# A change to a kernel

A Trainium2 kernel in raw Bass. Each change is traced through the code before it is run; then its result is given, and at the end why.

## The inputs

From the reference program:

~~~python
D_MODEL = 1024
BATCH = 1
SEQ = 128
DEPTH = 1
DEC_BATCH = 1
DEC_SEQ = 512
PAST_LEN = 128
GRID_W = 64
Q_BLOCK = 128
ROPE_THETA = 10000.0
LN_EPS = 1e-5
A_HEADS = 8
A_HEAD_DIM = 64
A_V_DIM = 2 * A_HEAD_DIM
B_HEADS = 16
B_KV_HEADS = 4
B_HEAD_DIM = 64
A_QK_W = A_HEADS * 2 * A_HEAD_DIM
A_V_W = A_HEADS * A_V_DIM
B_Q_W = B_HEADS * B_HEAD_DIM
B_KV_W = B_KV_HEADS * B_HEAD_DIM
IN_SPLITS = (A_QK_W, A_QK_W, A_V_W, B_Q_W, B_KV_W, B_KV_W, D_MODEL, D_MODEL)
IN_W = sum(IN_SPLITS)
IN_OFFSETS = [sum(IN_SPLITS[:i + 1]) for i in range(len(IN_SPLITS) - 1)]
N_GROUPS = 4
EXPERTS_PER_GROUP = 4
N_EXPERTS = N_GROUPS * EXPERTS_PER_GROUP
TOP_K_FINE = 2
EXPERT_FF = 512
DEEPNORM_ALPHA = (2 * DEPTH) ** 0.25
DEEPNORM_BETA = (8 * DEPTH) ** -0.25
kernel_name = "hybrid_diffattn_gqa_hiermoe_prefix_ctx_step"
~~~

The reference program's inputs, by name, type and shape:

~~~text
x_prompt: float32 [1, 128, 1024]
x_sample: float32 [1, 512, 1024]
cache_a_k: float32 [1, 1, 128, 8, 2, 64]
cache_a_v: float32 [1, 1, 128, 8, 128]
cache_b_k: float32 [1, 1, 128, 4, 64]
cache_b_v: float32 [1, 1, 128, 4, 64]
c: float32 [1, 1024]
c_ctx: float32 [1024]
w_ada: float32 [1, 1024, 6144]
b_ada: float32 [1, 6144]
w_in: float32 [1, 1024, 6656]
lambda_q1: float32 [1, 64]
lambda_k1: float32 [1, 64]
lambda_q2: float32 [1, 64]
lambda_k2: float32 [1, 64]
a_subln_g: float32 [1, 128]
b_q_g: float32 [1, 64]
b_k_g: float32 [1, 64]
w_br_a: float32 [1, 1024, 1024]
w_br_b: float32 [1, 1024, 1024]
w_o: float32 [1, 1024, 1024]
ln1_g: float32 [1, 1024]
ln1_b: float32 [1, 1024]
w_coarse: float32 [1, 1024, 4]
b_coarse: float32 [1, 4]
w_fine: float32 [1, 1024, 16]
b_fine: float32 [1, 16]
w_gate_up: float32 [1, 16, 1024, 1024]
w_down: float32 [1, 16, 512, 1024]
ln2_g: float32 [1, 1024]
ln2_b: float32 [1, 1024]
~~~

## The kernel

This version passes the check below. Parts that the changes do not touch are left out, as marked.

~~~python
import math
from contextlib import ExitStack
import numpy as np
import concourse.bass as bass
from concourse import mybir
F32 = mybir.dt.float32
F32R = mybir.dt.float32r
I32 = mybir.dt.int32
U32 = mybir.dt.uint32
ACT = mybir.ActivationFunctionType
ALU = mybir.AluOpType
AX = mybir.AxisListType
P = 128
D = 1024
KD = D // P
N_LAT = 512
N_CTX = 128
TL = N_LAT // P
NT = TL + 1
PROMPT = TL
GRID_W = 64
HD = 64
# ... lines 23 to 26 left out
NE = 16
NG = 4
EPG = NE // NG
FF = 512
KF = FF // P
EPS = 1e-5
ALPHA = 2 ** 0.25
SCALE = HD ** -0.5
LAMBDA_INIT = 0.8 - 0.6 * math.exp(0.0)
CW = 512
NC_CH = 4
N_ADA = 6 * D // CW
NKEY = N_LAT + N_CTX
KCOL = NKEY + P
RSQRT_MAGIC = 0x5F3759DF
ROOT_SCALES = [-2 ** (-13 / 27), 2 ** (-4 / 9), -2 ** (-1 / 3)]
ROOT_MAGIC = RSQRT_MAGIC - round(13 / 27 * 2 ** 23) - 2 ** 31
MAPS_A = 2 * A_HEADS
PAIRS = 2 * P * NT
OVER = (PAIRS - NE) // P
TILES = NE + OVER
MORE = TILES - NE
# ... lines 49 to 55 stand in the diff
    link(dve.tensor_scalar(y.bitcast(I32), shifted, -1.0, float(RSQRT_MAGIC), ALU.mult, ALU.add))
    for _ in range(3):
        link(dve.tensor_tensor(half, y, y, ALU.mult))
        link(dve.scalar_tensor_tensor(half, half, -0.5, v, ALU.mult, ALU.mult))
        link(dve.scalar_tensor_tensor(y, half, 1.5, y, ALU.add, ALU.mult))
def rsqrt_column(dve, link, y, v, t, shifted):
    link(dve.tensor_scalar(shifted, v.bitcast(I32), 1, None, ALU.logical_shift_right))
    link(dve.tensor_scalar(y.bitcast(I32), shifted, -1.0, float(ROOT_MAGIC), ALU.mult, ALU.add))
    for a in ROOT_SCALES:
        link(dve.scalar_tensor_tensor(t, y, v, y, ALU.mult, ALU.mult))
        link(dve.scalar_tensor_tensor(y, t, 3 * a * a, y, ALU.subtract, ALU.mult))
def chain(eng, sem):
    count = [0]
    def link(ins):
        count[0] += 1
        ins.then_inc(sem, 1)
        eng.wait_ge(sem, count[0])
    return link
def over(ap, n, shape):
    return ap.unsqueeze(n).to_broadcast(shape)
def hybrid_step(nc, t):
    with ExitStack() as ctx:
        def sb(name, shape, dt=F32, stack=ctx):
            return stack.enter_context(nc.sbuf_tensor(name, shape, dt))
        def sem(name):
            return ctx.enter_context(nc.semaphore(name))
        def dram(name, shape, dt=F32):
            return nc.dram_tensor(name, shape, dt, kind="Internal").ap()
        pair = [ctx.enter_context(nc.psum_tensor(f"psum_pair{i}", [P, 2 * CW], F32)) for i in range(4)]
        q_scr = dram("q_transposed", (MAPS_A + B_HEADS, P, NT * P))
        k_scr = dram("k_transposed", (MAPS_A + B_KV, P, KCOL))
        va_scr = dram("values_a", (P, NT, D))
        vb_scr = dram("values_b", (P, NT, B_KV * HD))
        gate_scr = dram("gate_tanh", (NT, P, 2 * D))
# ... lines 90 to 96 stand in the diff
        pick_cols = sb("pick_cols", [P, 2])
        pick_rows = sb("pick_rows", [N_ADA, N_ADA, 2])
        cond = sb("cond", [P, KD, 2])
        cond_t = sb("cond_tanh", [P, KD, 2])
        mod_t = sb("mod_transposed", [P, 2 * KD, 2])
        lam_s = sb("lambda_sums", [P, 2])
        lam_e = sb("lambda_exps", [P, 2])
        nlam = sb("minus_lambda", [P, 1])
        w_raw = sb("w_raw", [P, NC_CH, 2, CW])
        w_parts = [sb("w_parts0", [P, 2, NC_CH, 2, CW], F32R)]
        sx = ExitStack()
        ada_early = sb("ada_raw_early", [P, 2, NC_CH, 2, CW], F32, sx)
        sx.close()
        w_parts.append(sb("w_parts1", [P, 2, NC_CH, 2, CW], F32R))
        raw_in = [sem(f"w_raw_in{c}") for c in range(NC_CH)]
        hi_done = sem("w_hi_done")
        lo_done = sem("w_lo_done")
        const_in = sem("const_in")
        lam_in_s = sem("lambda_in")
# ... lines 116 to 170 left out
        def bank(n):
            return pair[(n % 4) // 2][:, (n % 2) * CW:(n % 2 + 1) * CW]
        def turned(n):
            return pair[2 + n % 2]
# ... lines 175 to 180 left out
        for i, (kind, b, ci, tt) in enumerate(units):
# ... lines 182 to 227 left out
        s3a = ExitStack()
        bundles = [(0, h) for h in range(A_HEADS)] + [(1, g) for g in range(B_KV)]
        sr = ExitStack()
        ada_ring = sb("ada_raw", [P, NC_CH, 2, CW], F32, sr)
        sr.close()
# ... lines 233 to 236 left out
        s12 = ExitStack()
# ... lines 238 to 248 left out
        s1 = ExitStack()
# ... lines 250 to 257 left out
        s1.close()
        s2 = ExitStack()
# ... lines 260 to 273 left out
        s2.close()
        s12.close()
        s3 = ExitStack()
# ... lines 277 to 288 left out
        s3.close()
        s3a.close()
# ... lines 291 to 313 left out
        def spair(m):
            return pair[m % 2]
        def obank(j):
            return pair[3][:, (j % 2) * CW:(j % 2) * CW + P]
# ... lines 318 to 321 left out
        def copy_turned(eng, copy, j):
# ... lines 323 to 327 left out
            copy(dst, pair[2][:, 0:w]).then_inc(pt_full[j % 2], 1)
# ... lines 329 to 333 left out
            eng.dma_start(qtb[s][:, 0:nq].bitcast(F32), q_scr[mq:mq + nq].rearrange("m p q -> p m q")).then_inc(done, 16)
            for g in range(2):
                for part in range(2):
                    eng.dma_start(ktb[s][HD * part:HD * part + HD, 0:nk, g].bitcast(F32),
                                  k_scr[mk:mk + nk, HD * g:HD * g + HD].rearrange("m p q -> p m q")).then_inc(done, 16)
        def load_v(eng, bi, done):
            kind, h = bundles[bi]
            s, w = bi % 2, HD if kind else P
            eng.dma_start(vb[s][:, 0:NT, 0:w], (vb_scr if kind else va_scr)[:, :, w * h:w * h + w]).then_inc(done, 16)
            eng.dma_start(vb[s][:, NT, 0:w], t["cache_b_v"][0, 0, :, h] if kind else t["cache_a_v"][0, 0, :, h]).then_inc(done, 16)
        s4 = ExitStack()
        sw = ExitStack()
        raw_b = sb("w_raw_b", [P, NC_CH, 2, CW], F32, sw)
        raw_c = sb("w_raw_c", [P, NC_CH, 2, CW], F32, sw)
        x1_b = sb("x1_rows_b", [P, 2, D], F32, sw)
        sw.close()
        ot_hi = [sb("oA_turned_hi", [P, KD, NT * P], F32R, s4)]
        ot_lo = [sb("oA_turned_lo", [P, KD, NT * P], F32R, s4)]
# ... lines 352 to 360 stand in the diff
        ctl = sb("control", [P, 1 + TILES], I32, s4)
        st4 = sb("row_stats", [P, 12], F32, s4)
        mv4 = sb("row_mean_var", [P, 2], F32, s4)
        va4 = sb("row_var", [P, 1], F32, s4)
        rs4 = sb("row_rstd", [P, 1], F32, s4)
        hf4 = sb("row_root_step", [P, 1], F32, s4)
        sh4 = sb("row_shift", [P, 1], I32, s4)
        before = sb("earlier_tokens", [P, P], F32, s4)
        ones = sb("ones", [P, P], F32, s4)
        tab = sb("tables", [P, TAB_W], F32, s4)
        s4a = ExitStack()
        ot_hi.append(sb("oB_turned_hi", [P, KD, NT * P], F32R, s4a))
        ot_lo.append(sb("oB_turned_lo", [P, KD, NT * P], F32R, s4a))
        OS = 3
        oin = sb("o_rows", [P, OS, D], F32, s4a)
        gin = sb("gate_rows", [P, 2, CW], F32, s4a)
        sqb = sb("o_squares", [P, D], F32, s4a)
        gated = sb("gated_b", [P, CW], F32, s4a)
# ... lines 379 to 383 left out
        s4a.close()
        s4b = ExitStack()
# ... lines 386 to 390 left out
        w_rt = sb("router_weights", [P, KD, NG + NE], F32, s4b)
        b_rt = sb("router_bias", [P, NG + NE], F32, s4b)
        s4b.close()
        s7 = ExitStack()
# ... lines 395 to 404 left out
        s7.close()
        s5 = ExitStack()
        mc = sb("coarse_max", [P, NT], F32, s5)
        oh_g = sb("group_pick", [P, NT, NG], F32, s5)
        ex = sb("exp_args", [P, NT, NG + 1], F32, s5)
        ee = sb("exps", [P, NT, NG + 1], F32, s5)
        prod = sb("route_products", [P, NT, NG, EPG], F32, s5)
        fs = sb("fine_logits", [P, NT, EPG], F32, s5)
        m1 = sb("fine_max", [P, NT], F32, s5)
        m2 = sb("fine_second", [P, NT], F32, s5)
        pk = [sb(f"fine_pick{i}", [P, NT, EPG], F32, s5) for i in range(2)]
        pri = sb("pick_priority", [P, NT], F32, s5)
        choice = [sb(f"expert_pick{i}", [P, NT, NG, EPG], F32, s5) for i in range(2)]
        mask = sb("expert_mask", [P, NT, NE], F32, s5)
        den = sb("weight_denom", [P, NT], F32, s5)
        posn = sb("positions", [P, NT + 1, NE], F32, s5)
        sofar = sb("counts_so_far", [P, NE], F32, s5)
        nov = sb("over_tiles", [P, NE], F32, s5)
        tri = sb("over_products", [P, NE, NE], F32, s5)
        ovc = sb("over_cumulated", [P, NE], F32, s5)
        v2 = sb("over_base", [P, NE], F32, s5)
        slotf = sb("slot_numbers", [P, NT, 2], F32, s5)
        cf = sb("control_f", [P, 1 + TILES], F32, s5)
        cle = sb("over_compare", [P, MORE, NE], F32, s5)
# ... lines 429 to 434 stand in the diff
        xt_lo = sb("expert_in_lo", [P, KD, P], F32R, s6)
        th = sb("gate_tanh_rows", [P, FF], F32, s6)
        ac = sb("expert_hidden", [P, FF], F32, s6)
        at_hi = sb("hidden_hi", [P, KF, P], F32R, s6)
        at_lo = sb("hidden_lo", [P, KF, P], F32R, s6)
        yo = sb("expert_out_rows", [P, D], F32, s6)
        x1_c = sb("x1_rows_c", [P, D], F32, s6)
        s6.close()
        exp_in = sem("route_exp_in")
        exp_out = sem("route_exp_out")
        ones_done = sem("ones_done")
# ... lines 446 to 456 stand in the diff
        pool_turn = sem("gpsimd_turns")
        xs_in = sem("expert_in")
        x_turned = sem("expert_in_turned")
        xh_done = sem("expert_in_hi_done")
        xl_done = sem("expert_in_split")
        moe_used = sem("moe_chunks_used")
        raw_b_in = [sem(f"w_raw_b_in{c}") for c in range(NC_CH)]
        raw_c_in = [sem(f"w_raw_c_in{c}") for c in range(NC_CH)]
        th_done = sem("gate_tanh_done")
        silu_done = sem("silu_done")
        hid_done = sem("hidden_done")
        aturned = sem("hidden_turned")
        ah_done = sem("hidden_hi_done")
        al_done = sem("hidden_split")
        y_copied = sem("expert_out_copied")
        y_st = sem("expert_out_stored")
        y_free = sem("expert_out_free")
        s7_in = sem("gate2_in")
# ... lines 475 to 488 left out
        def landing(place, c):
            return ((w_raw, raw_in, NB), (raw_b, raw_b_in, 0), (raw_c, raw_c_in, 0))[place][0][:, c]
        def landed(place, turn, c):
            done, earlier = ((raw_in, NB), (raw_b_in, 0), (raw_c_in, 0))[place]
            return done[c], 16 * (earlier + turn + 1)
        def expert_hi(place, c):
            return hi_c[:, c] if place == 2 else w_parts[1 - place][:, 0, c]
        def expert_lo(place, c):
            return lo_c[:, c] if place == 2 else w_parts[1 - place][:, 1, c]
        def used(q):
            return NC_CH * q + OFF
# ... lines 500 to 511 left out
        def middle_tiles(eng):
            return eng.value_load(ctl[0:1, 0:1], min_val=NE - 2, max_val=TILES - 2)
        s4.close()
# ... lines 515 to 537 left out
        for tt in range(NT + 2):
# ... lines 539 to 553 left out
        def _(sp):
# ... lines 555 to 633 left out
            def expert_in(block, tile, r):
                q, place, _ = block
                e = sp.value_load(ctl[0:1, bass.ds(1 + tile, 1)], min_val=0, max_val=NE - 1)
                for c in range(NC_CH):
                    sp.wait_ge(lo_done, NC_CH * (NB + q - 3) + c + 1)
                    sp.dma_start(landing(place, c), expert_chunk(bass.ds(e, 1), r, c).rearrange("p o k n -> p (o k) n")).then_inc(
                        landed(place, 0, c)[0], 16)
# ... lines 641 to 655 left out
        def _(act):
# ... lines 657 to 799 left out
            act.activation(ee[:], ex[:], ACT.Exp).then_inc(exp_out, 1)
            for sm in (xh_done, th_done, ah_done, y_copied):
                act.nop().then_inc(sm, OFF)
            def split_hi_moe(block):
                q, place, turn = block
                for c in range(NC_CH):
                    act.wait_ge(*landed(place, turn, c))
                    if not (isinstance(q, int) and q < 3):
                        act.wait_ge(moe_used, used(q - 3) + c + 1)
                    act.copy(expert_hi(place, c), landing(place, c)).then_inc(hi_done, 1)
            def round_x(tile):
                act.wait_ge(x_turned, tile + 1 + OFF)
                act.copy(xt_hi[:].rearrange("p k q -> p (k q)"), pair[1][:]).then_inc(xh_done, 1)
            def gate_tanh(tile, q):
                act.wait_ge(moe_used, used(q + 1))
                act.wait_ge(hid_done, tile + OFF)
                act.activation(th[:], pair[0][:, 0:FF], ACT.Tanh, scale=0.5).then_inc(th_done, 1)
            def take_out(tile, q):
                act.wait_ge(moe_used, used(q + 1))
                act.wait_ge(y_free, tile + OFF)
                act.activation(yo[:], pair[3][:], ACT.Copy, scale=out_now[:, 2:3].bitcast(F32)).then_inc(y_copied, 1)
            def round_hidden(tile):
                act.wait_ge(aturned, tile + 1 + OFF)
                act.activation(at_hi[:].rearrange("p k q -> p (k q)"), pair[2][:, 0:FF], ACT.Copy,
# ... lines 824 to 864 left out
        def _(dve):
# ... lines 866 to 880 left out
            def rope(x, nh, tt, free):
# ... lines 882 to 885 left out
                dve.tensor_tensor(rt[:, 0:w].rearrange("p (m d) -> p m d", m=nh), xs,
                                  over(cosd[:, tt], 1, [P, nh, HD]), ALU.mult)
                dve.tensor_tensor(uv[:, :, :, 0], xv[:, :, :, 1], over(nsin[:, tt], 1, [P, nh, HD // 2]), ALU.mult)
                last = dve.tensor_tensor(uv[:, :, :, 1], xv[:, :, :, 0], over(sind[:, tt], 1, [P, nh, HD // 2]),
                                         ALU.mult)
                if free is None:
                    link(last)
                else:
                    sm, val = free
                    last.then_inc(sm, 1)
                    dve.wait_ge(sm, val)
                link(dve.tensor_tensor(rr[:, 0:w], rt[:, 0:w], ru[:, 0:w], ALU.add))
            def post(i):
# ... lines 899 to 925 left out
                elif kind in ("bq", "bkv"):
# ... lines 927 to 937 left out
                    dve.tensor_tensor(qn[:, 0:w].rearrange(s3, d=HD), bank(n)[:, 0:w].rearrange(s3, d=HD),
                                      over(rs8[:, 0:nh], 2, [P, nh, HD]), ALU.mult).then_inc(pj_free[n % 4], 1)
# ... lines 940 to 946 left out
                    link(dve.tensor_tensor(dst.rearrange(s3, d=HD), qn[:, 0:w].rearrange(s3, d=HD),
                                           over(gain[:], 1, [P, nh, HD]), ALU.mult))
# ... lines 949 to 953 left out
            def after(i):
# ... lines 955 to 959 left out
                if ci < 4:
# ... lines 961 to 966 left out
                    dve.nop().then_inc(mod_done, 1)
# ... lines 968 to 978 left out
            dve.tensor_copy(pick_rows[:], over(ident[0:N_ADA, 0:N_ADA], 2, [N_ADA, N_ADA, 2])).then_inc(pick_done, 1)
            dve.tensor_reduce(pick_cols[:], ident[:].rearrange("p (g r) -> p r g", r=32)[:, 0:2], AX.X,
                              ALU.add).then_inc(pick_done, 1)
            for tt in range(NT):
                dve.wait_ge(x_in[tt], 16)
                for h in range(2):
                    last = dve.bn_stats(stats[:, tt, 6 * h:6 * h + 6], x5[:, tt, h * CW:(h + 1) * CW])
                link(last)
# ... lines 987 to 1016 left out
            for j in range(NJ + 4):
# ... lines 1018 to 1025 left out
                if 0 <= i < NJ and jobs[i][1] == 0:
# ... lines 1027 to 1031 left out
                    link(dve.reciprocal(rinv[:, s0:s0 + 2], rsum[:, s0:s0 + 2]))
# ... lines 1033 to 1040 left out
                if 0 <= i < NJ:
                    bi, kind, r, tt, m = jobs[i]
                    slot, w = m % RR, HD if kind else P
                    if kind:
                        link(dve.reciprocal(rinv[:, slot:slot + 1], rsum[:, slot:slot + 1]))
# ... lines 1046 to 1050 left out
            def norm_o(z):
# ... lines 1052 to 1058 left out
                dve.tensor_tensor(o, o, over(ors[:], 2, [P, A_HEADS, P]), ALU.mult).then_inc(on_done, 1)
# ... lines 1060 to 1074 left out
            def merge(v):
# ... lines 1076 to 1085 left out
                else:
                    dve.nop().then_inc(mg_done, 1)
# ... lines 1088 to 1120 left out
            def first_norm(tt):
# ... lines 1122 to 1125 left out
                for h in range(2):
# ... lines 1127 to 1129 left out
                    dve.tensor_tensor(y[:, c], bank(n), bc[:, cnd, 0, c], ALU.mult).then_inc(pj_free[n % 4], 1)
                    dve.wait_ge(pj_free[n % 4], n // 4 + 1)
                    if h == 0:
                        dve.wait_ge(x4_in[tt % 2], 16 * (tt // 2 + 1))
                    link(dve.scalar_tensor_tensor(y[:, c], xr[:, tt % 2, c], ALPHA, y[:, c], ALU.mult, ALU.add))
                    last = row_stats(y, h)
                last.then_inc(ya_done, 1)
                dve.wait_ge(ya_done, tt + 1)
                dve.wait_ge(s4b_in, 6 * 16)
                row_norm(y, y, ln1[:, 0], ln1[:, 1], (x1_done, tt + 1))
            def second_norm(tt):
                cnd = 0 if tt == PROMPT else 1
                y = yb[:, tt % 2]
                row_stats(y, 0)
                link(row_stats(y, 1))
                row_norm(y, rows[:, tt], bc[:, cnd, 2], bc[:, cnd, 1], (h2_done, tt + 1))
            def take_logits(tt):
                n = tail_no["L", tt]
                dve.wait_ge(pj_ready, n + 1)
# ... lines 1149 to 1154 stand in the diff
                if tt == 0:
                    dve.wait_ge(mod_in, 64)
                    link(dve.tensor_scalar(bc[:, :, 2], bc[:, :, 2], 1.0, None, ALU.add))
                second_norm(tt)
                if tt >= 1:
                    take_logits(tt - 1)
            take_logits(NT - 1)
            dve.wait_ge(h2_done, NT)
            dve.wait_ge(x1_st[0], 16 * 3)
            dve.wait_ge(x1_st[1], 16 * 2)
            dve.memset(ones[:], 1.0).then_inc(ones_done, 1)
            dve.wait_ge(tab_in, 32)
            lc, lf = logit[:, :, 0:NG], logit[:, :, NG:].rearrange("p t (g e) -> p t g e", g=NG)
            w4 = over(tab[:, T_PRI:T_PRI + NG], 1, [P, NT, NG])
            def pick_max(dst, src, top):
                link(dve.tensor_reduce(top, src, AX.X, ALU.max))
                link(dve.tensor_tensor(dst, src, over(top, 2, [P, NT, NG]), ALU.is_equal))
                link(dve.tensor_tensor(dst, dst, w4, ALU.mult))
                link(dve.tensor_reduce(pri[:], dst, AX.X, ALU.max))
                link(dve.tensor_tensor(dst, dst, over(pri[:], 2, [P, NT, NG]), ALU.is_equal))
            pick_max(oh_g[:], lc, mc[:])
            link(dve.tensor_tensor(ex[:, :, 0:NG], lc, over(mc[:], 2, [P, NT, NG]), ALU.subtract))
            link(dve.tensor_tensor(prod[:], lf, over(oh_g[:], 3, [P, NT, NG, EPG]), ALU.mult))
            link(dve.tensor_reduce(fs[:], prod[:].rearrange("p t g e -> p t e g"), AX.X, ALU.add))
            pick_max(pk[0][:], fs[:], m1[:])
            link(dve.scalar_tensor_tensor(fs[:], pk[0][:], -3.0e38, fs[:], ALU.mult, ALU.add))
            pick_max(pk[1][:], fs[:], m2[:])
            dve.tensor_tensor(ex[:, :, NG], m2[:], m1[:], ALU.subtract).then_inc(exp_in, 1)
            for i in range(2):
                link(dve.tensor_tensor(choice[i][:], over(oh_g[:], 3, [P, NT, NG, EPG]),
                                       over(pk[i][:], 2, [P, NT, NG, EPG]), ALU.mult))
            pick = [x[:].rearrange("p t g e -> p t (g e)") for x in choice]
            dve.tensor_tensor(mask[:], pick[0], pick[1], ALU.add).then_inc(mask_done, 1)
# ... lines 1188 to 1196 stand in the diff
            link(dve.tensor_copy(sofar[:], tile_sum[:, 0]))
            for q in range(1, NT):
                link(dve.tensor_tensor(posn[:, q], posn[:, q], sofar[:], ALU.add))
                link(dve.tensor_tensor(sofar[:] if q < NT - 1 else posn[:, NT], sofar[:], tile_sum[:, q], ALU.add))
            cnt = posn[:, NT]
            link(dve.tensor_scalar(nov[:], cnt, float(P), None, ALU.is_gt))
            for k in range(2, NT):
                link(dve.scalar_tensor_tensor(nov[:], cnt, float(k * P), nov[:], ALU.is_gt, ALU.add))
            link(dve.tensor_tensor(tri[:], tab[:, T_TRI:T_ROW].rearrange("p (a b) -> p a b", a=NE),
                                   over(nov[:], 1, [P, NE, NE]), ALU.mult))
            link(dve.tensor_reduce(ovc[:], tri[:], AX.X, ALU.add))
            v1 = tab[:, T_ROW:T_ROW + NE]
            link(dve.tensor_tensor(v2[:], ovc[:], nov[:], ALU.subtract))
            link(dve.tensor_scalar(v2[:], v2[:], float(NE - 1), float(P), ALU.add, ALU.mult))
            link(dve.tensor_tensor(v2[:], v2[:], v1, ALU.subtract))
            pos = posn[:, 0:NT]
            p16 = prod[:].rearrange("p t g e -> p t (g e)")
            link(dve.scalar_tensor_tensor(p16, pos, float(P), over(v2[:], 1, [P, NT, NE]), ALU.is_ge, ALU.mult))
            link(dve.tensor_tensor(pos, pos, p16, ALU.add))
            link(dve.tensor_tensor(pos, pos, over(v1, 1, [P, NT, NE]), ALU.add))
            for i in range(2):
# ... lines 1218 to 1226 stand in the diff
                                   over(tab[:, T_MORE:T_MORE + MORE], 2, [P, MORE, NE]), ALU.is_le))
            link(dve.tensor_reduce(cf[:, 1 + NE:], cle[:], AX.X, ALU.add))
            link(dve.tensor_scalar(cf[:, 1 + NE:], cf[:, 1 + NE:], float(NE - 1), None, ALU.min))
            dve.tensor_copy(ctl[:], cf[:]).then_inc(route_done, 1)
            for sm in (xl_done, silu_done, hid_done, al_done):
                dve.nop().then_inc(sm, OFF)
            def split_lo_moe(block):
                q, place, _ = block
                for c in range(NC_CH):
                    dve.wait_ge(hi_done, NC_CH * (NB + q) + c + 1)
                    dve.tensor_tensor(expert_lo(place, c), landing(place, c), expert_hi(place, c).bitcast(F32),
                                      ALU.subtract).then_inc(lo_done, 1)
            def rest_x(tile):
                dve.wait_ge(xh_done, tile + 1 + OFF)
                dve.tensor_tensor(xt_lo[:].rearrange("p k q -> p (k q)"), pair[1][:],
                                  xt_hi[:].rearrange("p k q -> p (k q)").bitcast(F32), ALU.subtract).then_inc(xl_done, 1)
            def silu(tile):
                dve.wait_ge(th_done, tile + 1 + OFF)
                dve.wait_ge(aturned, tile + OFF)
                dve.scalar_tensor_tensor(ac[:], th[:], 1.0, pair[0][:, 0:FF], ALU.add, ALU.mult).then_inc(silu_done, 1)
            def times_up(tile, q):
                dve.wait_ge(moe_used, used(q + 1))
                dve.wait_ge(silu_done, tile + 1 + OFF)
                dve.tensor_tensor(ac[:], ac[:], pair[0][:, FF:], ALU.mult).then_inc(hid_done, 1)
            def rest_hidden(tile):
                dve.wait_ge(ah_done, tile + 1 + OFF)
                dve.scalar_tensor_tensor(at_lo[:].rearrange("p k q -> p (k q)"), pair[2][:, 0:FF], 0.5,
# ... lines 1254 to 1265 stand in the diff
            rest_x(1)
            rest_hidden(0)
            with dve.Fori(0, middle) as i:
                split_lo_moe(down_block(i))
                silu(i + 1)
                split_lo_moe(gate_block(i + 2))
                times_up(i + 1, up_block(i + 1)[0])
                rest_x(i + 2)
                split_lo_moe(up_block(i + 2))
                rest_hidden(i + 1)
            split_lo_moe(down_block(middle))
            silu(middle + 1)
            split_lo_moe(last_block(middle + 1))
            times_up(middle + 1, up_block(middle + 1)[0])
            rest_hidden(middle + 1)
            def combine(tt):
                cnd = 0 if tt == PROMPT else 1
                y = ya[:, tt]
# ... lines 1284 to 1307 left out
        def _(pe):
# ... lines 1309 to 1314 left out
            def project(i):
# ... lines 1316 to 1320 left out
                if kind == "ada":
                    for kk in range(KD):
# ... lines 1323 to 1326 left out
                        last = pe.matmul(bank(n)[32 * g:32 * g + 32], cond_cols[:, kk], src[:, kk % 2],
                                         start=kk < 4, stop=kk >= 4)
                    last.then_inc(pj_ready, 1)
# ... lines 1330 to 1333 left out
                for kk in range(KD):
# ... lines 1335 to 1342 left out
                    last = pe.matmul(bank(n), a_lo, hi, start=False, stop=end)
                last.then_inc(pj_ready, 1)
            def turn(i):
                kind, b, ci, tt = units[i]
                if kind == "ada":
# ... lines 1348 to 1350 left out
                    if ci < 4:
                        for j in range(4):
# ... lines 1353 to 1355 left out
                            last = pe.matmul(out, bias12[:, j * P:(j + 1) * P], pick_rows[:, ci], start=False, stop=True,
                                             skip_group_check=True)
                    else:
                        out = turned(n)[0:2, 0:CW]
                        pe.matmul(out, pick_cols[:], mod_parts[:, ci % 2], start=True, stop=False)
                        last = pe.matmul(out, pick_rows[:, ci], bias12[:], start=False, stop=True)
                    last.then_inc(tr_ready, 1)
# ... lines 1363 to 1369 left out
                for m in range(B_KV if kind in ("bkv", "cbk") else 8):
                    src = hl[:, s, m].rearrange("p h d -> p (h d)")
                    last = pe.transpose(turned(n)[:, m * P:(m + 1) * P], src.bitcast(F32), ident[:])
                last.then_inc(tr_ready, 1)
# ... lines 1374 to 1381 left out
            for k in range(KD):
                n = H_GROUP0 + k
                wait_turned(n)
                for tt in range(NT):
                    last = pe.transpose(turned(n)[:, tt * P:(tt + 1) * P], x5[:, tt, k * P:(k + 1) * P], ident[:])
                last.then_inc(tr_ready, 1)
# ... lines 1388 to 1401 left out
            def scores(m):
# ... lines 1403 to 1411 left out
                for g in range(2):
                    for k0, c0, w in runs:
                        last = pe.matmul(spair(m)[:, c0:c0 + w], q, k[:, g, k0:k0 + w], start=g == 0, stop=g == 1)
                last.then_inc(s_ready, 1)
            def turn_p(j):
# ... lines 1417 to 1421 left out
                for k in range(width(j) // P):
                    last = pe.transpose(pair[2][:, k * P:(k + 1) * P], src[:, k * P:(k + 1) * P], ident[:])
                last.then_inc(t_ready, 1)
            def times_v(j):
# ... lines 1426 to 1431 left out
                tiles = [PROMPT] if tt == PROMPT else list(range(TL)) + [NT]
                w = HD if kind else P
                for k, vt in enumerate(tiles):
                    last = pe.matmul(obank(j)[:, 0:w], ptb[:, j % 2, k], vb[bi % 2][:, vt, 0:w], start=k == 0, stop=k == len(tiles) - 1)
                last.then_inc(pv_ready, 1)
# ... lines 1437 to 1447 left out
            def turn_rows(n, src):
                wait_turned(n)
                for k in range(KD):
                    last = pe.transpose(turned(n)[:, k * P:(k + 1) * P], src[:, k * P:(k + 1) * P], ident[:])
                last.then_inc(tr_ready, 1)
# ... lines 1453 to 1463 left out
            def three_passes(out, a_hi, a_lo, b, nk):
                for kk in range(nk):
# ... lines 1466 to 1468 left out
                    last = pe.matmul(out, a_lo[:, kk], hi, start=False, stop=kk == nk - 1)
                return last
# ... lines 1471 to 1486 left out
            for tt in range(NT + 2):
# ... lines 1488 to 1496 left out
                if tt >= 2:
                    q = tt - 2
                    pe.wait_ge(s4b_in, 6 * 16)
                    pe.wait_ge(h2_done, q + 1)
                    turn_rows(TR_H + q, rows[:, q])
                    n = tail_no["L", q]
                    wait_bank(n)
                    pe.wait_ge(tr_free[(TR_H + q) % 2], (TR_H + q) // 2 + 1)
                    for k in range(KD):
                        last = pe.matmul(bank(n)[:, 0:NG + NE], h2t[:, k], w_rt[:, k], start=k == 0, stop=k == KD - 1)
                    last.then_inc(pj_ready, 1)
            pe.wait_ge(mask_done, 1)
            pe.wait_ge(ones_done, 1)
            pe.wait_ge(tab_in, 32)
            for i in range(4):
                pe.wait_ge(pj_free[i], (N_PJ2 + 3 - i) // 4)
            for i in range(2):
                pe.wait_ge(tr_free[i], (N_TR2 + 1 - i) // 2)
            for i, left in enumerate((before, ones)):
# ... lines 1516 to 1521 stand in the diff
                pe.wait_ge(xs_in, 16 * (tile + 1))
                for k in range(KD):
                    last = pe.transpose(pair[1][:, k * P:(k + 1) * P], xs[:, k * P:(k + 1) * P], ident[:])
                last.then_inc(x_turned, 1)
            def half_of_hidden(tile, block, r):
                q, place, _ = block
                if r == 0:
                    pe.wait_ge(xl_done, tile + 1 + OFF)
                    pe.wait_ge(hid_done, tile + OFF)
                out = pair[0][:, r * FF:(r + 1) * FF]
                for c in range(NC_CH):
                    pe.wait_ge(lo_done, NC_CH * (NB + q) + c + 1)
                    for k in range(2):
                        kk = 2 * c + k
                        hi, lo = expert_hi(place, c)[:, k], expert_lo(place, c)[:, k]
                        pe.matmul(out, xt_hi[:, kk], hi, start=kk == 0, stop=False)
                        pe.matmul(out, xt_hi[:, kk], lo, start=False, stop=False)
                        last = pe.matmul(out, xt_lo[:, kk], hi, start=False, stop=kk == KD - 1)
                    last.then_inc(moe_used, 1)
            def down(tile, block):
                q, place, _ = block
                pe.wait_ge(al_done, tile + 1 + OFF)
                pe.wait_ge(y_copied, tile + OFF)
                for c in range(NC_CH):
                    pe.wait_ge(lo_done, NC_CH * (NB + q) + c + 1)
                    out = pair[3][:, (c // 2) * CW:(c // 2 + 1) * CW]
                    for k in range(2):
                        kk = 2 * (c % 2) + k
                        hi, lo = expert_hi(place, c)[:, k], expert_lo(place, c)[:, k]
                        pe.matmul(out, at_hi[:, kk], hi, start=kk == 0, stop=False)
                        pe.matmul(out, at_hi[:, kk], lo, start=False, stop=False)
                        last = pe.matmul(out, at_lo[:, kk], hi, start=False, stop=kk == KF - 1)
                    last.then_inc(moe_used, 1)
            def turn_hidden(tile):
                pe.wait_ge(hid_done, tile + 1 + OFF)
                for k in range(KF):
                    last = pe.transpose(pair[2][:, k * P:(k + 1) * P], ac[:, k * P:(k + 1) * P], ident[:])
                last.then_inc(aturned, 1)
# ... lines 1560 to 1578 left out
        def _(pool):
# ... lines 1580 to 1655 left out
                pool.wait_ge(pst_st[i], 16 * ((N_PST + 1 - i) // 2))
                pool.wait_ge(ms_st[i], 16 * (N_MS // 2))
            for bi, (kind, h) in enumerate(bundles):
                pool.wait_ge(o_out, job_end[bi])
                c0, w = (D + 2 * P * h, 2 * P) if kind else (P * h, P)
                pool.dma_start(o_scr[:, :, c0:c0 + w].rearrange("t p c -> p t c"), ost[:, bi % 2, :, 0:w]).then_inc(o_st[bi % 2], 16)
            for i in range(2):
                pool.wait_ge(o_st[i], 16 * (len(bundles) // 2))
            pool.dma_start(gcol[:], t["a_subln_g"][0].rearrange("(d o) -> d o", o=1)).then_inc(gcol_in, 16)
            def load_gate(v):
                if v >= 2:
                    pool.wait_ge(mg_done, v - 1)
                c0 = (v // NT % 2) * D + (v // (2 * NT)) * CW
                pool.dma_start(gin[:, v % 2], gate_scr[v % NT, :, c0:c0 + CW]).then_inc(g_in[v % 2], 16)
            load_gate(0)
            load_gate(1)
            pool.dma_start(before[:], t["k_before"]).then_inc(tab_in, 16)
            pool.dma_start(tab[:], t["k_tab"][0:1, :].to_broadcast([P, TAB_W])).then_inc(tab_in, 16)
# ... lines 1674 to 1684 stand in the diff
                pool.dma_start(ln1[:, i], t["ln1_b" if i else "ln1_g"][0:1, :].to_broadcast([P, D])).then_inc(s4b_in, 16)
            for w, b, c0, c1 in (("w_coarse", "b_coarse", 0, NG), ("w_fine", "b_fine", NG, NG + NE)):
                pool.dma_start(w_rt[:, :, c0:c1], t[w][0].rearrange("(k p) n -> p k n", p=P)).then_inc(s4b_in, 16)
                pool.dma_start(b_rt[:, c0:c1], t[b][0:1, :].to_broadcast([P, c1 - c0])).then_inc(s4b_in, 16)
            pool.wait_ge(s4b_in, 6 * 16)
            for tt in range(NT):
                pool.wait_ge(x1_done, tt + 1)
                pool.dma_start(x1_scr[tt], yb[:, tt % 2]).then_inc(x1_st[tt % 2], 16)
                pool.wait_ge(h2_done, tt + 1)
                pool.dma_start(h2_scr[tt * P:(tt + 1) * P], rows[:, tt]).then_inc(h2_st, 16)
            pool.wait_ge(x1_st[0], 48)
            pool.wait_ge(x1_st[1], 32)
            pool.wait_ge(h2_st, 16 * NT)
            pool.wait_ge(tr_ready, N_TR2)
# ... lines 1699 to 1733 stand in the diff
            for tile in (1, 2):
                pool.wait_ge(x_turned, tile + OFF)
                gather(table[:, tile, 1:2])
            with pool.Fori(0, middle) as i:
                store_rows(i, 2)
            store_rows(middle, 1)
            pool.wait_ge(y_free, middle + 1 + OFF)
            store_rows(middle + 1, 0)
            pool.wait_ge(xs_in, 16 * (middle + 3))
            pool.nop().then_inc(moe_over, 1)
            pool.wait_ge(out_cleared, 16 * NT)
            for tt in range(NT):
                dst = t["y_prompt"][0] if tt == PROMPT else t["y_sample"][0, tt * P:(tt + 1) * P]
                pool.wait_ge(zg_done, tt + 1)
                pool.dma_start(dst, ya[:, tt], accum_op=ALU.add).then_inc(out_st, 16)
            for s in range(2):
                pool.wait_ge(vst_st[s], vst_total[s])
                pool.wait_ge(ms_st[s], 16 * (N_MS // 2))
# ... lines 1752 to 1758 left out
def shape_constants():
# ... lines 1760 to 1766 left out
    return {
        "k_ident": np.eye(P, dtype=f),
        "k_pick": pick,
        "k_cos": np.repeat(np.cos(ang).astype(f), 2, axis=1),
# ... lines 1771 to 1773 left out
        "k_tab": np.concatenate([np.tril(np.ones((NE, NE), f)).ravel(), P * np.arange(NE, dtype=f), f([4, 3, 2, 1]),
                                 2 * np.arange(MORE // 2, dtype=f), np.arange(TILES, dtype=f),
                                 np.arange(MORE, dtype=f)]).reshape(1, TAB_W),
    }
def kernel(**inputs):
# ... lines 1779 to 1784 left out
    conds = np.stack([np.asarray(inputs["c_ctx"]), np.asarray(inputs["c"])[0]], axis=-1)
# ... lines 1786 to 1795 left out
~~~

## The check

Each version is built for the chip and then run in the instruction-level simulator with its race detector on. The run must end, and the outputs must be finite and agree with the reference within bounds. A version can fail by a data race, a semaphore race, a deadlock, NaN or inf, wrong values, a read of memory that it has not written, or a refusal by the build. The simulator fills memory that was never written with NaN and refuses most reads of bytes that still belong to an earlier tile. The race detector takes semaphore waits and drains, with what follows from them, as order. Queue order serves between TensorE's matmuls and transposes, except in the row-tile case below; on another engine it does not order a compute instruction's write after an earlier compute instruction's read, whatever the distance. It also counts as data races, when nothing orders them, two engines on one PSUM bank and 32-partition quadrant, reads included; two matmuls from different row tiles of one tiling mode into one bank and quadrant; and two Pool instructions in which different Q7 cores both read or both write the same 16 partitions, the cores being counted from each operand's start partition. A wait on an engine's compute instruction covers its earlier compute instructions. Most reads of SBUF or PSUM bytes last written under another tensor's name are refused, padding included.

## Change 1, to the kernel above

~~~diff
--- before.py
+++ after.py
@@ -49,7 +49,7 @@
 T_TRI, T_ROW, T_PRI, T_PAIR, T_TILE, T_MORE = np.cumsum([0, NE * NE, NE, NG, MORE // 2, TILES]).tolist()
 TAB_W = T_MORE + MORE
 OFF = 3
-TCOLS = 32
+TCOLS = TILES + 1
 NOBODY = 4096
 def rsqrt(dve, link, y, v, half, shifted):
     link(dve.tensor_scalar(shifted, v.bitcast(I32), 1, None, ALU.logical_shift_right))
@@ -90,7 +90,6 @@
         mod_scr = dram("modulation", (2, 6 * D))
         o_scr = dram("attention_out", (NT, P, 2 * D))
         x1_scr = dram("x_after_ln1", (NT, P, D))
-        table_scr = dram("slot_table", (P * TCOLS, 4), U32)
         h2_scr = dram("h2_rows", (NT * P, D))
         pair_scr = dram("pair_rows", (2 * NT * P, D))
         ident = sb("identity", [P, P])
@@ -352,9 +351,11 @@
         rows = sb("rows", [P, NT, D], F32, s4)
         logit = sb("logits", [P, NT, NG + NE], F32, s4)
         slot_i = sb("slot_of_pair", [P, NT, 2], U32, s4)
-        words = sb("words_of_pair", [P, NT, 2, 4], U32, s4)
-        pair_w = words[:, :, :, 2].bitcast(F32)
-        pos_bits = sb("position_bits", [P, NT, 2], U32, s4)
+        words = sb("words_of_pair", [P, 2, NT, 3], F32, s4)
+        pair_w = words[:, :, :, 2]
+        place_i = sb("place_tile_of_pair", [P, 2, NT, 2], U32, s4)
+        place = sb("place_tile_values", [P, 2, NT, 2], F32, s4)
+        places = sb("places", [P, P], F32, s4)
         table = sb("words_of_slot", [P, TCOLS, 4], U32, s4)
         row_now = sb("rows_wanted", [P, 1], U32, s4)
         out_now = sb("rows_written", [P, 4], U32, s4)
@@ -429,6 +430,10 @@
         s5.close()
         s6 = ExitStack()
         hi_c = sb("w_hi_c", [P, NC_CH, 2, CW], F32R, s6)
+        s6a = ExitStack()
+        at_place = sb("place_pick", [P, 2, NT, P], F32, s6a)
+        tile_words = sb("tile_words", [P, 2, NT, 3, TILES], F32, s6a)
+        s6a.close()
         lo_c = sb("w_lo_c", [P, NC_CH, 2, CW], F32R, s6)
         xs = sb("expert_in", [P, D], F32, s6)
         xt_hi = sb("expert_in_hi", [P, KD, P], F32R, s6)
@@ -446,11 +451,10 @@
         mask_done = sem("mask_done")
         pre_done = sem("positions_done")
         route_done = sem("route_done")
-        slot_done = sem("slots_done")
         words_set = sem("pair_words_set")
-        blank_st = sem("slot_table_cleared")
-        scat_st = sem("slot_words_scattered")
-        table_in = sem("slot_table_in")
+        picks_done = sem("slot_picks_done")
+        slots_ready = sem("slot_words_ready")
+        table_done = sem("slot_table_done")
         h2_st = sem("h2_stored")
         xs_clear = sem("expert_in_cleared")
         row_set = sem("rows_wanted_set")
@@ -1149,6 +1153,9 @@
                 dve.wait_ge(s4b_in, 6 * 16)
                 dve.tensor_tensor(logit[:, tt], bank(n)[:, 0:NG + NE], b_rt[:], ALU.add).then_inc(pj_free[n % 4], 1)
                 dve.wait_ge(pj_free[n % 4], n // 4 + 1)
+            dve.wait_ge(words_set, 4)
+            link(dve.tensor_scalar(words[:, :, :, 0:2], words[:, :, :, 0:2].bitcast(U32), -1.0, float(NOBODY), ALU.mult, ALU.add))
+            link(dve.tensor_copy(places[:], places[:].bitcast(U32)))
             dve.wait_ge(gate1_in, 32)
             for tt in range(NT):
                 first_norm(tt)
@@ -1188,9 +1195,8 @@
             dve.wait_ge(exp_out, 1)
             link(dve.tensor_reduce(den[:], ee[:, :, 0:NG], AX.X, ALU.add))
             link(dve.scalar_tensor_tensor(den[:], ee[:, :, NG], 1.0, den[:], ALU.add, ALU.mult))
-            dve.wait_ge(words_set, 2)
-            link(dve.reciprocal(pair_w[:, :, 0], den[:]))
-            link(dve.tensor_tensor(pair_w[:, :, 1], pair_w[:, :, 0], ee[:, :, NG], ALU.mult))
+            link(dve.reciprocal(pair_w[:, 0], den[:]))
+            link(dve.tensor_tensor(pair_w[:, 1], pair_w[:, 0], ee[:, :, NG], ALU.mult))
             dve.wait_ge(pre_done, 1)
             tile_sum = pair[0][:, NT * NE:2 * NT * NE].rearrange("p (t e) -> p t e", e=NE)
             link(dve.tensor_copy(posn[:, 0:NT].rearrange("p t e -> p (t e)"), pair[0][:, 0:NT * NE]))
@@ -1218,9 +1224,18 @@
                 link(dve.tensor_tensor(p16, pos, pick[i], ALU.mult))
                 link(dve.tensor_reduce(slotf[:, :, i], p16, AX.X, ALU.add))
             link(dve.tensor_copy(slot_i[:], slotf[:]))
-            link(dve.tensor_scalar(pos_bits[:], slot_i[:], P - 1, 5, ALU.bitwise_and, ALU.logical_shift_left))
-            link(dve.tensor_scalar(slot_i[:], slot_i[:], 7, None, ALU.logical_shift_right))
-            dve.tensor_tensor(slot_i[:], slot_i[:], pos_bits[:], ALU.bitwise_or).then_inc(slot_done, 1)
+            link(dve.tensor_scalar(place_i[:, 0], slot_i[:], P - 1, None, ALU.bitwise_and))
+            link(dve.tensor_scalar(place_i[:, 1], slot_i[:], 7, None, ALU.logical_shift_right))
+            link(dve.tensor_copy(place[:], place_i[:]))
+            tiles = tab[:, T_TILE:T_TILE + TILES]
+            for i in range(2):
+                link(dve.tensor_tensor(tile_words[:, i, :, 2], over(tiles, 1, [P, NT, TILES]),
+                                       over(place[:, 1, :, i], 2, [P, NT, TILES]), ALU.is_equal))
+                for w in range(3):
+                    link(dve.tensor_tensor(tile_words[:, i, :, w], tile_words[:, i, :, 2],
+                                           over(words[:, i, :, w], 2, [P, NT, TILES]), ALU.mult))
+                dve.tensor_tensor(at_place[:, i], over(places[:], 1, [P, NT, P]),
+                                  over(place[:, 0, :, i], 2, [P, NT, P]), ALU.is_equal).then_inc(picks_done, 1)
             link(dve.tensor_scalar(cf[:, 0:1], ovc[:, NE - 1:NE], float(NE - 2), None, ALU.add))
             link(dve.tensor_copy(cf[:, 1:1 + TILES], tab[:, T_TILE:T_TILE + TILES]))
             link(dve.tensor_tensor(cle[:], over(ovc[:], 1, [P, MORE, NE]),
@@ -1254,12 +1269,16 @@
                                          at_hi[:].rearrange("p k q -> p (k q)").bitcast(F32),
                                          ALU.mult, ALU.subtract).then_inc(al_done, 1)
             dve.memset(xs[:], 0.0).then_inc(xs_clear, 1)
+            dve.wait_ge(slots_ready, 1)
+            slot_words = pair[2][:, 0:3 * TILES].rearrange("p (w t) -> p t w", w=3)
+            dve.tensor_scalar(table[:, 0:TILES, 0:2], slot_words[:, :, 0:2], -1.0, float(NOBODY), ALU.mult, ALU.add).then_inc(table_done, 1)
+            dve.tensor_copy(table[:, 0:TILES, 2].bitcast(F32), slot_words[:, :, 2]).then_inc(table_done, 1)
             dve.wait_ge(route_done, 1)
             middle = middle_tiles(dve)
             split_lo_moe((0, 0, 0))
+            rest_x(0)
             split_lo_moe((1, 1, 0))
             split_lo_moe(gate_block(1))
-            rest_x(0)
             silu(0)
             split_lo_moe(up_block(1))
             times_up(0, 1)
@@ -1516,6 +1535,12 @@
                 last = pe.matmul(pair[0][:, i * NT * NE:(i + 1) * NT * NE], left[:], mask[:].rearrange("p t e -> p (t e)"),
                                  start=True, stop=True)
             last.then_inc(pre_done, 1)
+            for i in range(2):
+                pe.wait_ge(picks_done, i + 1)
+                for tt in range(NT):
+                    last = pe.matmul(pair[2][:, 0:3 * TILES], at_place[:, i, tt], tile_words[:, i, tt].rearrange("p w t -> p (w t)"),
+                                     start=i == 0 and tt == 0, stop=i == 1 and tt == NT - 1)
+            last.then_inc(slots_ready, 1)
             for sm in (x_turned, moe_used, aturned):
                 pe.nop().then_inc(sm, OFF)
             def turn_x(tile):
@@ -1674,11 +1699,10 @@
             for v in range(4 * NT - 2):
                 load_gate(v + 2)
                 if v == 0:
-                    pool.iota(words[:, :, :, 0], [[P, NT], [NT * P, 2]], base=0, channel_multiplier=1).then_inc(words_set, 1)
-                    pool.iota(words[:, :, :, 1:4], [[P, NT], [0, 2], [0, 3]], base=0, channel_multiplier=1).then_inc(words_set, 1)
-                    pool.iota(table[:], [[0, TCOLS], [0, 4]], base=NOBODY, channel_multiplier=0).then_inc(words_set, 1)
-                    pool.wait_ge(words_set, 3)
-                    pool.dma_start(table_scr.rearrange("(p n) w -> p n w", n=TCOLS), table[:]).then_inc(blank_st, 16)
+                    pool.iota(words[:, :, :, 0].bitcast(U32), [[NT * P, 2], [P, NT]], base=0, channel_multiplier=1).then_inc(words_set, 1)
+                    pool.iota(words[:, :, :, 1].bitcast(U32), [[0, 2], [P, NT]], base=0, channel_multiplier=1).then_inc(words_set, 1)
+                    pool.iota(places[:].bitcast(U32), [[1, P]], base=0, channel_multiplier=0).then_inc(words_set, 1)
+                    pool.iota(table[:, TILES], [[0, 4]], base=NOBODY, channel_multiplier=0).then_inc(words_set, 1)
             pool.wait_ge(mg_done, 4 * NT)
             pool.wait_ge(pj_ready, N_PJ + 4 * NT)
             for i in range(2):
@@ -1699,35 +1723,28 @@
             pool.dma_start(ln2_g, t["ln2_g"][0:1, :].to_broadcast([P, D])).then_inc(s7_in, 16)
             for c in range(2):
                 pool.dma_start(g2[:, c], mod_scr[c:c + 1, 5 * D:6 * D].to_broadcast([P, D])).then_inc(s7_in, 16)
-            pool.wait_ge(blank_st, 16)
-            pool.wait_ge(slot_done, 1)
-            for tt in range(NT):
-                for c in range(2):
-                    pool.indirect_dma_start(out=table_scr, out_offset=bass.IndirectOffsetOnAxis(ap=slot_i[:, tt, c:c + 1], axis=0),
-                                            in_=words[:, tt, c], in_offset=None).then_inc(scat_st, 16)
-            pool.wait_ge(scat_st, 16 * 2 * NT)
-            pool.dma_start(table[:], table_scr.rearrange("(p n) w -> p n w", n=TCOLS)).then_inc(table_in, 16)
             pool.wait_ge(route_done, 1)
             middle = middle_tiles(pool)
             pool.wait_ge(xs_clear, 1)
-            pool.wait_ge(table_in, 16)
             last_token, last_pair = pool.to_reg(NT * P - 1), pool.to_reg(2 * NT * P - 1)
             def gather(who):
                 pool.indirect_dma_start(out=xs[:], out_offset=None, in_=h2_scr, in_offset=bass.IndirectOffsetOnAxis(ap=who, axis=0),
                                         bounds_check=last_token, oob_is_err=False).then_inc(xs_in, 16)
+            pool.wait_ge(table_done, 1)
             gather(table[:, 0, 1:2])
+            pool.wait_ge(table_done, 2)
             pool.tensor_copy(out_now[:], table[:, 0]).then_inc(y_free, OFF)
             def store_rows(tile, left):
+                if left > 1:
+                    pool.tensor_copy(row_now[:], table[:, bass.ds(tile + 3, 1), 1]).then_inc(row_set, 1)
+                    pool.wait_ge(x_turned, tile + 3 + OFF)
+                    pool.wait_ge(row_set, tile + 1)
+                    pool.nop().then_inc(pool_turn, 1)
+                    gather(row_now[:])
                 pool.wait_ge(y_copied, tile + 1 + OFF)
                 pool.nop().then_inc(pool_turn, 1)
                 pool.indirect_dma_start(out=pair_scr, out_offset=bass.IndirectOffsetOnAxis(ap=out_now[:, 0:1], axis=0), in_=yo[:],
                                         in_offset=None, bounds_check=last_pair, oob_is_err=False).then_inc(y_st, 16)
-                if left > 1:
-                    pool.wait_ge(x_turned, tile + 3 + OFF)
-                    pool.tensor_copy(row_now[:], table[:, bass.ds(tile + 3, 1), 1]).then_inc(row_set, 1)
-                    pool.wait_ge(row_set, tile + 1)
-                    pool.nop().then_inc(pool_turn, 1)
-                    gather(row_now[:])
                 pool.wait_ge(y_st, 16 * (tile + 1))
                 if left:
                     pool.tensor_copy(out_now[:], table[:, bass.ds(tile + 1, 1)].rearrange("p o w -> p (o w)")).then_inc(y_free, 1)
~~~

### Trace

1. Hunks in order.
- `TCOLS` goes from 32 to `TILES + 1`. PAIRS = 1280, OVER = 9, TILES = 25, so TCOLS = 26.
- DRAM `table_scr` goes.
- `words` becomes F32 [P,2,NT,3]. `place_i`, `place` and `places` are new, and `pos_bits` goes. `table` stays [P,TCOLS,4] U32.
- `at_place` and `tile_words` are placed in s6a, under the later `lo_c`.
- Semaphores `slot_done`, `blank_st`, `scat_st` and `table_in` go; `picks_done`, `slots_ready` and `table_done` come.
- VectorE converts `words` and `places` after `words_set` 4, builds one-hots, and later fills `table` from pair[2]. `rest_x(0)` moves up.
- TensorE gains ten matmuls into pair[2].
- Pool gets new iotas and loses the scatter and reload. `store_rows` issues its gather first.

2. Who writes `words`? Iotas fill words 0 and 1: 640*i + 128*tt + p, and 128*tt + p. VectorE turns both into 4096 - value after `words_set` 4. Word 2 comes from `pair_w[:, 0]` and `pair_w[:, 1]`, before the products with `words[:, i, :, w]`. Pool issues the iotas at v == 0, after `load_gate(2)` waits for `mg_done` 1, and merges precede this VectorE point. All three words are written, and no cycle appears.

3. Are the picks right? `place_i[:, 0]` is slot & 127 and `place_i[:, 1]` is slot >> 7. For slot 300 they are 44 and 2. `tile_words[:, i, :, 2]` gets the tile match, w = 0 and 1 multiply from it, and w = 2 overwrites it last, each linked. `at_place` compares 0..127 with 44. Its `picks_done` increment follows the linked products, so `picks_done` i + 1 covers both matmul operands. The shapes [P,NT,25] and [P,NT,128] agree.

4. The matmuls: lhsT is [pair, place], rhs is [pair, 75], and out is pair[2][:, 0:75], 300 bytes in one bank. `start` is true only for i = 0, tt = 0, and `stop` only for i = 1, tt = 4. The Trainium skill's PSUM page says the first matmul of a group clears the written-bits of the bank and the later ones add; no other group opens in that bank between them. The earlier waits on both `tr_free` semaphores cover the previous readers. The next transpose there waits for `hid_done` 4, which `times_up(0)` gives after the VectorE reads of pair[2]. Order holds.

5. Does s6a meet live data? `at_place` takes 5120 bytes and `tile_words` 3000, inside the 16384 bytes of `lo_c`. The s5 names sum to under 5 KiB and lie within the extent of `hi_c`. VectorE writes `lo_c` after its wait on `slots_ready`, hence after the matmuls read. The left-out s4b and s7 lines are not needed for this order.

6. Does moving `rest_x(0)` close a cycle? It needs `xh_done` 4, from `round_x(0)`, from `turn_x(0)`, from the gather into `xs`, from `table_done` 1, which VectorE has already issued. The SP load of q = 3 waits on `lo_done` of q = 0, split before `rest_x(0)`. The ScalarE order is left out, but TensorE's first half needed `xl_done` 4 before the change as well. No printed line closes a cycle.

7. `table`, word by word. The writes are:
- Pool: `pool.iota(table[:, TILES], [[0, 4]], ...)`, which is column 25, words 0 to 3.
- VectorE: `dve.tensor_scalar(table[:, 0:TILES, 0:2], ...)`, columns 0 to 24, words 0 and 1.
- VectorE: `dve.tensor_copy(table[:, 0:TILES, 2].bitcast(F32), ...)`, columns 0 to 24, word 2.
Who writes word 3 of columns 0 to 24? The removed `pool.iota(table[:], [[0, TCOLS], [0, 4]], ...)` did, and the removed reload of `table_scr` did again. No printed line of the new version does, and every hunk that names `table` is printed.

8. Is word 3 read? `row_now` and the gathers take word 1 only. However, `pool.tensor_copy(out_now[:], table[:, 0])` copies [P,4], 16 bytes per partition, of which bytes 12 to 15 are word 3 of column 0. It runs once `table_done` reaches 2, on every schedule. `store_rows` repeats it with `table[:, bass.ds(tile + 1, 1)]`, for columns 1 to 24 at most. Uses of `out_now` need only words 0 and 2, so the value is harmless, but the access is a read of bytes unwritten under the name `table`. They hold NaN fill, or bytes of an attention tensor that shared the space. The check refuses either.

9. `store_rows` indices: the last loop trip has tile = middle - 1, at most 22, so tile + 3 is at most 25, in range and filled by the iota. Order between that iota and its reads runs through `words_set` and `table_done`.

10. `row_now` is now copied before `pool.wait_ge(x_turned, tile + 3 + OFF)`. On trip 1 the gather of trip 0 used it as its index. That gather's `xs_in` is no longer implied. The wait on `y_st` 16, for the scatter issued after the gather, stands between. Whether that wait covers the index read is left open here; it is a possible race. It comes after the copy of `table[:, 0]` in any case.

11. Ranking: the four-word copy of `table[:, 0]` is certain and comes before the first `store_rows` trip, while the `row_now` overwrite is only possible and later. The forecast is a refused read of the never-written fourth word of `table`, at the first fill of `out_now`.

Verdict before the run: it reads memory that it has not written, or goes out of bounds (chance of passing: 4 in 100).

### Result

The version read memory that it had not written, or went out of bounds.

~~~text
RuntimeError: Attempt to read data for sbuf tensor words_of_slot (id: 80) accessed memory that's potentially conflicting with
  - p_difference (line 79, 
~~~

## Trying a fix

Step 7 of the trace already found this fault, and step 8 its reader. The message names `words_of_slot`, which is `table`, and its owner's bytes, `p_difference`; 79 is a line number given for `p_difference`, and the text is cut there. Filling all four words supplies the missing one.

~~~diff
--- before.py
+++ after.py
@@ -1703,5 +1703,5 @@
                     pool.iota(words[:, :, :, 1].bitcast(U32), [[0, 2], [P, NT]], base=0, channel_multiplier=1).then_inc(words_set, 1)
                     pool.iota(places[:].bitcast(U32), [[1, P]], base=0, channel_multiplier=0).then_inc(words_set, 1)
-                    pool.iota(table[:, TILES], [[0, 4]], base=NOBODY, channel_multiplier=0).then_inc(words_set, 1)
+                    pool.iota(table[:], [[0, TCOLS], [0, 4]], base=NOBODY, channel_multiplier=0).then_inc(words_set, 1)
             pool.wait_ge(mg_done, 4 * NT)
             pool.wait_ge(pj_ready, N_PJ + 4 * NT)
~~~

The iota writes all 26 columns, word 3 included, and VectorE overwrites words 0 to 2 of 25 columns after its wait for `words_set` 4, so both orders hold and no count or space total changes. The iota now touches more former attention bytes, at a point after the attention stores. The larger risk is the early overwrite of `row_now`, which the first fault may have hidden; the wait on `y_st` probably covers it. Chance of passing: 77 in 100.

The patched version passed the check.

The run confirms that filling word 3 of columns 0 to 24 is enough for the check; the patched version was not run on a chip. The patch removes the unwritten read; by the printed code it changes no value that is used, so it only satisfies the check. It gives up the narrowed iota of the change, and Pool again writes words 0 to 2 of those columns before VectorE overwrites them. Narrowing both copies into `out_now` to three words was another place to mend, untested.

## Why change 1 failed

The check supplies the rule: most reads of SBUF or PSUM bytes last written under another tensor's name are refused, padding included. Before the change, the iota over `table[:]` and the reload from `table_scr` wrote all four words, so the full-width copies were covered.

By the printed code, only `out_now` words 0 and 2 are used, and the copy keeps the U32 dtype, so on a chip stale bits in word 3 would reach nothing. Only the checker objects (chip: not run).

The trace in hindsight. Steps 7 and 8 decided it: a word-by-word list of the writers of `table`, then the full-width copy into `out_now`. The message settles the choice step 8 left open, NaN fill or bytes of an attention tensor, for the latter. Step 10's doubt about overwriting `row_now` concerns lines that stand unchanged in the patched version, so the checker accepts that order; whether a chip reads the index early enough is not run. Step 5 set the left-out s4b and s7 lines aside as not needed, and step 6 left the unprinted ScalarE order open; the passing run, with the same lines there, met no fault.

To carry over. When a change drops a whole-tensor initialisation or reload and writes only the fields in use, list the writers of every word and compare them with the full width of each remaining copy, since an unused padding word that is copied is still a read.
